# A change to a kernel

A Trainium2 kernel in Tile. Each change is traced through the code before it is run; then its result is given, and at the end why.

## The inputs

From the reference program:

~~~python
D_MODEL = 1024
BATCH = 1
SEQ = 1024
DEPTH = 2
CHUNK = 64
Q_BLOCK = 128
N_MIXERS = 2
EPS = 1e-6
A_HEADS = 8
A_LAT = 128
IDX_HEADS = 8
IDX_DIM = 64
TOPK_MAX = 256
A_Q_COLS = A_HEADS * A_LAT
A_IN_COLS = A_Q_COLS + A_LAT + IDX_HEADS * IDX_DIM + IDX_DIM + IDX_HEADS
B_HEADS = D_MODEL // 256
B_DK = D_MODEL // B_HEADS
B_DV = 2 * B_DK
B_IN_COLS = 2 * D_MODEL + 2 * (B_HEADS * B_DV)
ROPE_BASE = 10000.0
D_FF = 2816
CONV_W = 3
N_A = (DEPTH + N_MIXERS - 1) // N_MIXERS
N_B = DEPTH // N_MIXERS
kernel_name = 'hybrid_dsa_retention_convffn'
_drawn_inputs = setup_inputs
def setup_inputs(seed: int = 0) -> dict:
    key = jax.random.key(seed)
    ks = jax.random.split(key, 16)
    def nrm(k, shape, scale):
        return jax.random.normal(k, shape, jnp.float32) * scale
    return {
        'x': nrm(ks[0], (BATCH, SEQ, D_MODEL), 1.0),
        'norm_mix_g': 1.0 + nrm(ks[1], (DEPTH, D_MODEL), 0.02),
        'norm_ffn_g': 1.0 + nrm(ks[2], (DEPTH, D_MODEL), 0.02),
        'a_w_in': nrm(ks[3], (N_A, D_MODEL, A_IN_COLS), D_MODEL ** -0.5),
        'a_q_g': 1.0 + nrm(ks[4], (N_A, A_LAT), 0.02),
        'a_k_g': 1.0 + nrm(ks[5], (N_A, A_LAT), 0.02),
        'a_iq_g': 1.0 + nrm(ks[6], (N_A, IDX_DIM), 0.02),
        'a_ik_g': 1.0 + nrm(ks[7], (N_A, IDX_DIM), 0.02),
        'a_w_out': nrm(ks[8], (N_A, A_Q_COLS, D_MODEL), A_Q_COLS ** -0.5),
        'b_w_in': nrm(ks[9], (N_B, D_MODEL, B_IN_COLS), D_MODEL ** -0.5),
        'b_out_g': 1.0 + nrm(ks[10], (N_B, B_HEADS * B_DV), 0.02),
        'b_w_out': nrm(ks[11], (N_B, B_HEADS * B_DV, D_MODEL), (B_HEADS * B_DV) ** -0.5),
        'f_w_up': nrm(ks[12], (DEPTH, D_MODEL, 2 * D_FF), D_MODEL ** -0.5),
        'f_conv_w': nrm(ks[13], (DEPTH, CONV_W, 2 * D_FF), CONV_W ** -0.5),
        'f_conv_b': nrm(ks[14], (DEPTH, 2 * D_FF), 0.01),
        'f_w_down': nrm(ks[15], (DEPTH, D_FF, D_MODEL), D_FF ** -0.5),
    }
def setup_inputs(seed=0):
    import zlib
    import numpy as np
    out = dict(_drawn_inputs(seed))
    spreads = {}
    factors = {'a_q_g': 8.0,
     'a_k_g': 8.0,
     'a_iq_g': 3.569,
     'a_ik_g': 3.693,
     'b_out_g': 5.844,
     'f_conv_b': 4.841}
    for name, (base, spread) in spreads.items():
        noise = np.random.default_rng([zlib.crc32(name.encode()), seed]).standard_normal(out[name].shape)
        drawn = base * np.exp(spread * noise) if base else spread * noise
        out[name] = __import__('jax').numpy.asarray(drawn.astype(out[name].dtype))
    for name, factor in factors.items():
        out[name] = (out[name] * factor).astype(out[name].dtype)
    return out
~~~

## The kernel

This version passes the check below. Parts that the changes do not touch are left out, as marked.

~~~python
import numpy as np
from contextlib import ExitStack
from concourse import mybir
import concourse.bass as bass
F32 = mybir.dt.float32
F32R = mybir.dt.float32r
F16 = mybir.dt.float16
I32 = mybir.dt.int32
AF = mybir.ActivationFunctionType
ALU = mybir.AluOpType
PSUM = bass.MemoryType.PSUM
DRAM = bass.MemoryType.DRAM
D = 1024
T = 1024
H = 512
# ... lines 16 to 19 left out
TOPK = 256
INADM = -3.0e38
MASKED = -1.0e30
C_GMIX = 0
C_GFFN = 16
# ... lines 25 to 36 left out
AHEAD = 10
LAG = 3
IDX_FROM = 3
class Prog:
    def __init__(self, tc, ins, out):
        self.tc, self.nc, self.ins, self.out = tc, tc.nc, ins, out
    def plan_weights(self, phases):
        i = self.ins
        seq = []
        for ph, a in phases:
            if ph == "inproj":
                seq.append((i["wa_kw"], 576, False))
                seq += [(i["wa_in"][c], 1024, a == 1) for c in [8, 9, 10, 11, 12] + list(range(8))]
# ... lines 50 to 56 stand in the diff
                        seq += [(i["wb_qk"][n * 4 + c], 1024, False) for c in range(4)]
                        seq += [(i["wb_vg"][n, 0, kk], 1024, False) for kk in range(4)]
                    seq += [(i["wb_vg"][n, 1, kk], 1024, False) for kk in range(4)]
                    if n < 3:
                        seq += [(i["wb_qk"][(n + 1) * 4 + c], 1024, False) for c in range(4)]
                        seq += [(i["wb_vg"][n + 1, 0, kk], 1024, False) for kk in range(4)]
                    seq += [(i["wb_out"][n, mm], 1024, False) for mm in range(4)]
        self.wseq, self.wready, self.wpos = seq, [], 0
    def wprep(self):
        src, n, on_pool = self.wseq[len(self.wready)]
        nc = self.nc
        raw = self.wp.tile([128, 1024], F32, tag="raw", bufs=2, name="wraw")
        hi = self.wp.tile([128, 1024], F32R, tag="whi", bufs=3, name="whi")
        lo = self.wp.tile([128, 1024], F32R, tag="wlo", bufs=3, name="wlo")
        nc.sync.dma_start(raw[:, :n], src)
        nc.scalar.activation(hi[:, :n], raw[:, :n], AF.Copy)
        eng = nc.gpsimd if on_pool else nc.vector
        eng.tensor_tensor(lo[:, :n], raw[:, :n], hi[:, :n].bitcast(F32), ALU.subtract)
        self.wready.append((hi, lo))
    def prefetch(self, n):
        while len(self.wready) < n:
            self.wprep()
    def weight(self, ahead=2):
        i = self.wpos
        self.wpos += 1
        while len(self.wready) < min(i + 1 + ahead, len(self.wseq)):
            self.wprep()
        r = self.wready[i]
        self.wready[i] = None
        return r
    def bank(self):
        return self.pp.tile([128, 512], F32, tag="b", name="bank")
# ... lines 89 to 95 stand in the diff
        return self.kon[:, c:c + n]
    def mm3(self, ps, ah, al, bh, bl, first, last):
        mm = self.nc.tensor.matmul
        mm(ps, ah, bh, start=first, stop=False)
        mm(ps, ah, bl, start=False, stop=False)
        mm(ps, al, bh, start=False, stop=last)
    def split_psum(self, hi, lo, ps, scale=None):
        nc = self.nc
        if scale is None:
            i = nc.scalar.activation(hi, ps, AF.Copy)
            j = nc.vector.tensor_tensor(lo, ps, hi.bitcast(F32), ALU.subtract)
        else:
            i = nc.scalar.activation(hi, ps, AF.Copy, scale=scale)
            j = nc.vector.scalar_tensor_tensor(lo, ps, scale, hi.bitcast(F32), op0=ALU.mult, op1=ALU.subtract)
# ... lines 110 to 112 left out
    def bcast(self, r, cols):
        ps = self.bank()
        for j, c in enumerate(cols):
# ... lines 116 to 118 left out
    def gain_split(self, x, gc, slots=None):
# ... lines 120 to 122 left out
        def chunk(k):
            return self.split_psum(hh[:, k], hl[:, k], x[:, k], self.col(gc + k))
        return hh, hl, chunk
    def all_chunks(self, x, gc, slots=None):
        hh, hl, chunk = self.gain_split(x, gc, slots)
        for k in range(8):
            chunk(k)
        return hh, hl
    def square_sum(self, x, k):
        nc = self.nc
        if k == 0:
            self.acc = self.tp.tile([128, 512], F32, tag="acc", bufs=1, name="acc")
            nc.scalar.activation(self.acc, x[:, k], AF.Square)
        else:
            sq = self.tmp()
# ... lines 138 to 149 left out
    def load_x(self, half, pool, tag, between=lambda k: None):
# ... lines 151 to 156 left out
    def later(self, lag, fn):
        self.pend.append((self.nproj + lag, fn))
    def flush(self, upto=None):
        while self.pend and (upto is None or self.pend[0][0] <= upto):
            self.pend.pop(0)[1]()
    def proj_T(self, hh, hl, t0=0, w=None):
        wh, wl = w or self.weight()
        ps = self.bank()
# ... lines 165 to 170 left out
    def in_proj(self, half, hh, hl, steps, also=lambda j, q, qs: None):
        nc = self.nc
        st = lambda i: self.tok[half][i]
        mm = nc.tensor.matmul
        s0 = half * H
        ea = lambda i: self.sel[:, 10 * i:10 * i + 10]
        def sums(ps, e, parts, first, last):
            for i, p in enumerate(parts):
                mm(ps, e, p, start=first and i == 0, stop=last and i == 1)
        def squares(ps):
            n, w = ps.shape
            sq, hi, lo = self.tmp()[:n, :w], self.tmp(F32R)[:n, :w], self.tmp(F32R)[:n, :w]
            nc.scalar.activation(sq, ps, AF.Square)
            nc.scalar.activation(hi, sq, AF.Copy)
            nc.gpsimd.tensor_tensor(lo, sq, hi.bitcast(F32), ALU.subtract)
            return hi, lo
        kct = self.k4.tile([128, 2, 512], F32, tag="k4", name="kct")
# ... lines 188 to 193 left out
        nc.scalar.activation(kt[:72], pk[:72], AF.Copy)
        sqk = squares(pk[:64])
        steps((0, 10)[half])
        pc = self.proj_T(hh, hl)
        nc.scalar.activation(ct, pc, AF.Copy)
# ... lines 199 to 201 left out
        if half == 0:
            self.later(1, lambda: self.mean_square(0))
        self.later(1, lambda: sums(pms[:10], ea(1), sqc, False, False))
        steps((0, 10)[half])
        q0 = 256 if half == 0 else 0
        qs = (self.ogp, self.hp)[half].tile([128, 8, H - q0], F32R, tag=("og", "h")[half], name="qs")
        for j in range(4):
            pq = self.proj_T(hh, hl, q0)
            sq = squares(pq[:, q0:])
            self.later(1, lambda j=j, sq=sq: sums(pms[:10, q0:], ea(2 + j), sq, False, j == 3))
            th, tl = self.tmp(F32R), self.tmp(F32R)
            self.split_psum(th[:, q0:], tl[:, q0:], pq[:, q0:], self.col(C_GQI))
# ... lines 214 to 220 stand in the diff
        def rms():
            pr, pw = self.bank(), self.bank()
            for j in range(4):
                nc.tensor.transpose(pr[:, j * 10:(j + 1) * 10], ms[:10, j * 128:(j + 1) * 128],
                                    self.ident[:10, :10])
                nc.tensor.transpose(pw[:, j * 8:(j + 1) * 8], kt[64:72, j * 128:(j + 1) * 128],
                                    self.ident[64:72, 64:72])
            v = self.small(40)
            vbc = v.rearrange("p (c b) -> p b c", b=4)
            nc.vector.tensor_tensor(vbc, self.kc(K_EPSA, 40).rearrange("p (b c) -> p b c", c=10),
                                    st(0).unsqueeze(2).to_broadcast([128, 4, 10]), ALU.mult)
# ... lines 232 to 234 left out
            nc.vector.scalar_tensor_tensor(
                self.wr[:, half * 4:half * 4 + 4], r[:, 8:].rearrange("p (c b) -> p b c", b=4), 8.0 ** -0.5,
                pw[:, :32].rearrange("p (b c) -> p b c", c=8), op0=ALU.mult, op1=ALU.mult)
            wr = self.wr[:, half * 4:half * 4 + 4]
            nc.vector.tensor_tensor(wr, wr, st(1).unsqueeze(2).to_broadcast([128, 4, 8]), ALU.mult)
        def idx_keys():
            bc = self.bcast(r, range(4))
            t = self.tmp()
            nc.vector.scalar_tensor_tensor(t[:64], kt[:64], self.cols[:64, C_GKI:C_GKI + 1], bc[:64],
                                           op0=ALU.mult, op1=ALU.mult)
            kh, kl = self.KH[:, s0:s0 + H], self.KL[:, s0:s0 + H]
            nc.scalar.activation(kh[:64], t[:64], AF.Copy)
# ... lines 247 to 249 left out
        def keys():
            bc = self.bcast(r, range(4, 8))
            t = self.tmp()
            nc.vector.scalar_tensor_tensor(t, ct, self.col(C_GK), bc, op0=ALU.mult, op1=ALU.mult)
            nc.scalar.activation(self.kTh[:, s0:s0 + H], t, AF.Copy)
            nc.vector.tensor_tensor(self.kTl[:, s0:s0 + H], t, self.kTh[:, s0:s0 + H].bitcast(F32), ALU.subtract)
            pv = self.bank()
            for j in range(4):
                nc.tensor.transpose(pv[:, j * 128:(j + 1) * 128], ct[:, j * 128:(j + 1) * 128], self.ident)
            for j in range(4):
                o = s0 + j * 128
                self.split_psum(self.cSh[:, o:o + 128], self.cSl[:, o:o + 128], pv[:, j * 128:(j + 1) * 128],
# ... lines 262 to 268 stand in the diff
        for j in range(8):
            pq = self.proj_T(hh, hl)
            steps((2, 6)[half])
            also(j, q, qs)
            sq = squares(pq)
            nc.scalar.activation(q[:, j], pq, AF.Copy, scale=self.col(C_GQ))
            def ssq(j=j, sq=sq):
                if j == 0:
                    pmq.append(self.bank())
                sums(pmq[0][:8], self.sel[:, 60 + 8 * j:68 + 8 * j], sq, j == 0, j == 7)
            self.later(1, ssq)
        def rms_q_copy():
            pmq.append(self.tmp())
            nc.scalar.activation(pmq[1][:8], pmq[0][:8], AF.Copy)
        def rms_q():
            ms = pmq[1]
            pr = self.bank()
            for j in range(4):
                nc.tensor.transpose(pr[:, j * 8:(j + 1) * 8], ms[:8, j * 128:(j + 1) * 128], self.ident[:8, :8])
            v = self.small(32)
            nc.vector.scalar_tensor_tensor(v.rearrange("p (b c) -> p b c", c=8),
                                           st(0).unsqueeze(2).to_broadcast([128, 4, 8]), 128 * EPS,
                                           pr[:, :32].rearrange("p (b c) -> p b c", c=8),
                                           op0=ALU.mult, op1=ALU.add)
            self.rsqrt(self.sq[:, half * 4:half * 4 + 4].rearrange("p b c -> p (b c)"), v, 32)
        self.later(1, rms_q_copy)
        self.later(2, rms_q)
        return q, qs
    @staticmethod
    def segs(L):
        if L <= 512:
            return [(0, L)]
        a = 512 if L - 512 >= 256 else 384
        return [(0, a), (a, L - a)]
    def indexer(self, b, qs, t0, masks):
        nc = self.nc
        L = 128 * (b + 1)
        o = 128 * ((b * (b + 1) - 6) // 2)
        masks[b] = sc = self.sc[:, o:o + L]
        for h in range(8):
            for (o, n) in self.segs(L):
                ps = self.bank()
                nc.tensor.matmul(ps[:, :n], qs[:, h, t0:t0 + 128], self.KH[:, o:o + n], start=True, stop=False)
                nc.tensor.matmul(ps[:, :n], qs[:, h, t0:t0 + 128], self.KL[:, o:o + n], start=False, stop=True)
                rl = self.tmp()
                nc.scalar.activation(rl[:, :n], ps[:, :n], AF.Relu)
                w = self.wr[:, b, h:h + 1]
                if h == 0:
                    nc.vector.tensor_scalar(sc[:, o:o + n], rl[:, :n], w, None, op0=ALU.mult)
                else:
                    nc.vector.scalar_tensor_tensor(sc[:, o:o + n], rl[:, :n], w, sc[:, o:o + n],
                                                   op0=ALU.mult, op1=ALU.add)
# ... lines 321 to 376 stand in the diff
        if g == 0:
            t0 = (b % 4) * 128
            qh = self.k4.tile([128, 8, 128], F32R, tag="k4", name="qh")
            ql = self.k4.tile([128, 8, 128], F32R, tag="k4", name="ql")
            qb = q[:, :, t0:t0 + 128]
            nc.scalar.activation(qh, qb, AF.Copy)
            nc.gpsimd.tensor_tensor(ql, qb, qh.bitcast(F32), ALU.subtract)
            self.qhl = (qh, ql)
        qh, ql = self.qhl
# ... lines 386 to 422 stand in the diff
        po = self.bank()
        def values(j, th, tl):
            self.mm3(po, self.cSh[:, j * 128:(j + 1) * 128], self.cSl[:, j * 128:(j + 1) * 128], th, tl,
                     j == 0, j == nk - 1)
        last = []
        for j in range(nk):
            pt = self.bank()
            for i in range(4):
                nc.tensor.transpose(pt[:, i * 128:(i + 1) * 128], lg[:, i, j * 128:(j + 1) * 128], self.ident)
            th, tl = self.tmp(F32R), self.tmp(F32R)
            self.split_psum(th, tl, pt)
            if len(last) == LAG:
                values(*last.pop(0))
            last.append((j, th, tl))
            yield
        for w in last:
            values(*w)
        pov = po.rearrange("p (h t) -> p h t", t=128)
        self.split_psum(oth[:, 4 * g:4 * g + 4, t0:t0 + 128], otl[:, 4 * g:4 * g + 4, t0:t0 + 128], pov)
        yield
    def out_proj(self, half, oth, otl, also=lambda m: None):
        nc = self.nc
        x = self.load_x(half, self.xp, "x")
        for m in range(8):
            ps = self.proj_T(oth, otl)
            nc.vector.tensor_tensor(x[:, m], x[:, m], ps, ALU.add)
            self.square_sum(x, m)
            nc.sync.dma_start(self.xd[0][half][m], x[:, m])
            also(m)
        return x
    def rotary(self, hh, hl, oh, ol, keep=None):
# ... lines 454 to 457 left out
        for d, (a, b, op) in enumerate(((p0, p1, ALU.subtract), (p1, p0, ALU.add))):
            u, v = keep[:, d] if keep is not None else self.tmp(), self.tmp()
            nc.vector.tensor_tensor(u, a, cos, ALU.mult)
            nc.vector.tensor_tensor(v, b, sin, ALU.mult)
            nc.vector.tensor_tensor(u, u, v, op)
            nc.scalar.activation(oh[:, d], u, AF.Copy)
            nc.vector.tensor_tensor(ol[:, d], u, oh[:, d].bitcast(F32), ALU.subtract)
    def tok_proj(self, hh, hl):
        ps = [self.bank() for _ in range(4)]
        for kk in range(4):
            wh, wl = self.weight()
            for j in range(4):
                for k2 in range(2):
                    k = kk * 2 + k2
                    w_h, w_l = wh[:, k2 * 512:(k2 + 1) * 512], wl[:, k2 * 512:(k2 + 1) * 512]
                    a, b = hh[:, k, j * 128:(j + 1) * 128], hl[:, k, j * 128:(j + 1) * 128]
                    self.mm3(ps[j], a, b, w_h, w_l, k == 0, k == 7)
        return ps
# ... lines 476 to 484 stand in the diff
            nc.vector.tensor_tensor(r2, tok(1), tok(1), ALU.mult)
            for dst, c, w in ((kn, K_A, r2), (kz, K_Z, r2), (ke, K_EG, tok(0))):
                nc.vector.tensor_tensor(dst, self.kc(c, 16).rearrange("p (n j) -> p n j", j=4),
                                        w.unsqueeze(1).to_broadcast([128, 4, 4]), ALU.mult)
        self.later(2, scales)
        self.cs = self.l1.tile([128, 2, 512], F32, tag="cs", name="cs")
        nc.sync.dma_start(self.cs, self.ins["cossin"][half])
        def qk_proj(n):
            qh = self.l1.tile([128, 2, 512], F32R, tag="qh", name="qh1")
            ql = self.l1.tile([128, 2, 512], F32R, tag="ql", name="ql1")
            self.rotary(hh, hl, qh, ql)
            kh = self.l1.tile([128, 2, 512], F32R, tag="kh", name="kh1")
            kl = self.l1.tile([128, 2, 512], F32R, tag="kl", name="kl1")
            kf = self.l1.tile([128, 2, 512], F32, tag="kf", name="kf") if half == 0 else None
            self.rotary(hh, hl, kh, kl, kf)
            return qh, ql, kh, kl, kf
        def v_proj():
            v = self.ogp.tile([128, 2, 4, 512], F32R, tag="og", name="v")
            for j, ps in enumerate(self.tok_proj(hh, hl)):
                self.split_psum(v[:, 0, j], v[:, 1, j], ps)
            return v[:, 0], v[:, 1]
        nxt = qk_proj(0)
        nxtv = v_proj()
        for n in range(4):
            qh, ql, kh, kl, kf = nxt
            vh, vl = nxtv
            sT = []
            for i in range(4):
# ... lines 513 to 519 left out
                sh = self.l1.tile([128, 512 - 128 * i], F32R, tag=f"th{i}", name=f"sTh{i}")
                sl = self.l1.tile([128, 512 - 128 * i], F32R, tag=f"tl{i}", name=f"sTl{i}")
                a = kn[:, n, i:i + 1]
                t = self.tmp()
                nc.vector.scalar_tensor_tensor(t[:, :128], ps[:, o:o + 128], a, self.kc(K_CAUS, 128),
                                               op0=ALU.mult, op1=ALU.mult)
                nc.scalar.activation(sh[:, :128], t[:, :128], AF.Copy)
# ... lines 527 to 544 left out
            for j in range(4):
# ... lines 546 to 555 left out
                sq = self.tmp()
                ss = self.small(1)
                nc.scalar.activation(sq, ps, AF.Square, accum_out=ss)
                ms = self.small(1)
# ... lines 560 to 579 left out
            if n < 3:
                nxt = qk_proj(n + 1)
# ... lines 582 to 607 left out
    def normaliser(self, x, gc, half):
        rbc = self.tp.tile([128, 512], F32, tag="rbc", bufs=1, name="rbc")
        self.nc.scalar.activation(rbc, self.bcast(self.tok[half][1], range(4)), AF.Copy)
        def chunk(k):
# ... lines 612 to 623 left out
    def add(self, o, a, b, op=ALU.add):
        self.nc.vector.tensor_tensor(o, a, b, op)
    def up_raw(self, l, c):
        raw = self.wp.tile([128, 1024], F32, tag="raw", bufs=2, name="wraw")
        self.nc.sync.dma_start(raw, self.ins["wf_up"][l, c])
        return raw
    def halves(self, raw, hi=None, lo=None):
        hi = self.wp.tile([128, 1024], F32R, tag="whi", bufs=3, name="whi") if hi is None else hi
# ... lines 632 to 634 left out
    def prep_b(self, l, c, raw, s3, own=None):
        add = self.add
        rb = self.up_raw(l, NFF + c)
        a11, a12, a21, a22 = raw[:, :512], raw[:, 512:], rb[:, :512], rb[:, 512:]
        t3 = s3.tile([128, 512], F32, tag="t3", name="t3")
        add(t3, a11, a21, ALU.subtract)
        add(a21, a21, a22)
        s1, a22 = self.halves(rb, *(own or ()))
        add(a11, rb[:, :512], a11, ALU.subtract)
        add(a12, a12, a11, ALU.subtract)
        s2, s4 = self.halves(raw)
        hi, lo = (s3.tile([128, 512], F32R, tag=t, name=t) for t in ("whi3", "wlo3"))
        return s1, s2, self.halves(t3, hi, lo)[0], s4, a22
    def first_inputs(self, x0):
        B = [self.hp.tile([128, 2, 4, 512], F32R, tag="h", name=n) for n in ("B11", "B21")]
        def chunks():
            for t, o in zip(B, (0, 4)):
                for k in (0, 2):
                    self.split(self.two(t, 0, k), self.two(t, 1, k), self.two(x0, o + k))
                    yield
        return B, chunks()
    def first_products(self, cs, B):
        nc = self.nc
        def out(ps, c, i):
            t = self.tmp()
            nc.scalar.activation(t, ps, AF.Copy)
            nc.sync.dma_start(self.pd[i][c], t)
        last = None
        for c in list(cs) + [None]:
            cur = None
            if c is not None:
                hi, lo = self.weight()
                a = self.bank()
                self.product(a, (hi[:, :512], lo[:, :512]), B[0], True, False)
                out(a, c, 0)
                cur = c, a, (hi[:, 512:], lo[:, 512:])
                yield
            if last:
                self.product(last[1], last[2], B[1], False, True)
# ... lines 674 to 680 stand in the diff
            chunk(k)
# ... lines 682 to 687 stand in the diff
            add(t2, x1[:, 4 + k], x0[:, k], ALU.subtract)
            self.split(T2[:, 0, k], T2[:, 1, k], t2)
            add(x0[:, 4 + k], x0[:, 4 + k], t2, ALU.subtract)
        for k in (0, 2):
            self.split(two(T4, 0, k), two(T4, 1, k), two(x0, 4 + k))
        for k in (0, 2):
            self.split(two(B22, 0, k), two(B22, 1, k), two(x1, 4 + k))
        for k in (0, 2):
            add(two(x1, k), two(x1, 4 + k), two(x1, k), ALU.subtract)
            self.split(two(T3, 0, k), two(T3, 1, k), two(x1, k))
        return T1, T2, T4, B22, T3
    def conv(self, l, c, ct, u):
        nc = self.nc
        w = lambda j: self.col(C_CONV + (l * 44 + c) * 4 + j)
        nc.scalar.activation(u, ct, AF.Identity, bias=w(3), scale=w(2))
        nc.vector.scalar_tensor_tensor(u[:, 1:], ct[:, :1023], w(1), u[:, 1:], op0=ALU.mult, op1=ALU.add)
        nc.vector.scalar_tensor_tensor(u[:, 2:], ct[:, :1022], w(0), u[:, 2:], op0=ALU.mult, op1=ALU.add)
    def ffn_first(self, x, tt, s3):
        nc, add = self.nc, self.add
# ... lines 707 to 714 stand in the diff
            c, a, a22, p1, (ca, cb, ua, ub) = p
            self.product(a, a22, T4, False, True)
            add(cb[:, :512], a, p1)
            self.conv(0, c, ca, ua)
            nc.scalar.activation(ua, ua, AF.Silu)
            nc.sync.dma_start(self.ud[0][0][c], ua)
            if late(c):
# ... lines 722 to 725 left out
        for c in range(NFF):
            s1, s2, s3_, s4, a22 = nxt
# ... lines 728 to 733 left out
            self.product(d, s1, T1, True, False)
# ... lines 735 to 739 left out
            self.product(a, s2, T2, True, False)
            u2 = self.tmp()
            add(u2, a, p1)
            self.product(d, s4, B22, False, True)
            add(ca[:, 512:], d, u2)
            if c + 1 < NFF:
                own = self.hp.tile([128, 2, 1024], F32R, tag="h", name="wb")
                nxt = self.prep_b(0, c + 1, self.up_raw(0, c + 1), s3, (own[:, 0], own[:, 1]))
            self.product(a, s3_, T3, False, False)
# ... lines 749 to 751 left out
        return self.down(0, tt, late)
    def ffn_whole(self, l, x):
        nc, add = self.nc, self.add
        x0, x1 = x
        two = self.two
        pre_n = PRE[l]
        def prep_a(c):
            raw = self.up_raw(l, c)
            return raw, self.halves(raw)
        def first(wa, keep=None):
            a, e = self.bank(), self.bank()
            self.product(a, wa[0], B11, True, False)
            p1 = self.tmp()
            nc.scalar.activation(p1, a, AF.Copy)
            self.product(e, wa[1], B21, True, True)
# ... lines 767 to 770 left out
        chunk = self.normaliser(x0, C_GFFN + 8 * l, 0)
        for k in range(8):
            chunk(k)
        yield
        (B11, B21), ch = self.first_inputs(x0)
        for _ in ch:
            pass
        wa = [prep_a(0)]
        yield
        pre = [first(wa[0][1])]
        tt, s3 = yield
        wa += [prep_a(c) for c in range(1, pre_n)]
        pre.append(first(wa[1][1]))
        self.mean_square(1)
# ... lines 785 to 792 stand in the diff
            ca, cb, ua, ub = (cu[c % 2][:, i] for i in range(4))
            if pre:
                a, c11 = pre.pop(0)
                nc.scalar.activation(ca[:, :512], c11, AF.Copy)
            else:
                a, _ = first(wn, ca[:, :512])
            d = self.bank()
            self.product(d, s1, T1, True, False)
            p5 = self.tmp()
            nc.scalar.activation(p5, d, AF.Copy)
            self.product(a, s2, T2, False, False)
            u2 = self.tmp()
            nc.scalar.activation(u2, a, AF.Copy)
            f = self.bank()
            self.product(f, a22, T4, True, True)
            p4 = self.tmp()
            nc.scalar.activation(p4, f, AF.Copy)
            self.product(d, s4, B22, False, True)
            add(ca[:, 512:], d, u2)
            self.product(a, s3_, T3, False, True)
            add(cb[:, :512], a, p4)
            add(cb[:, 512:], a, p5)
            if c + 1 < NFF:
                raw, wn = prep_a(c + 1) if c + 1 >= pre_n else (self.up_raw(l, c + 1), None)
                nxt = self.prep_b(l, c + 1, raw, s3)
# ... lines 818 to 822 left out
        self.down(l, tt, lambda c: False)
    def down(self, l, tt, late):
        nc, add = self.nc, self.add
# ... lines 826 to 828 left out
        def dn(i):
            g0, n, m = todo[i]
            raw = self.wp.tile([128, 1024], F32, tag="raw", bufs=2, name="wraw")
            nc.sync.dma_start(raw[:, :n * 128], self.ins["wf_dn"][l, m][:, g0 * 128:(g0 + n) * 128])
            hi = self.wp.tile([128, 1024], F32R, tag="whi", bufs=3, name="whi")
# ... lines 834 to 872 left out
        hs = None
        ahead = []
        for i, (g0, n, m) in enumerate(todo):
# ... lines 876 to 879 left out
            if m == 0 and not final:
                ahead = list(range(g0 + n, g0 + n + groups[i // 8 + 1][1]))
            if m >= 2 and ahead:
                gate(ahead.pop(0))
            if l == 0 and final:
                if m == 0:
                    hs = self.gain_split(y[0], C_GMIX + 8)
# ... lines 887 to 902 left out
    def run(self):
        nc, tc = self.nc, self.tc
        self.pend, self.nproj, self.tok = [], 0, [None, None]
        self.plan_weights([("inproj", 0), ("inproj", 1), ("outproj", 0), ("up", (0, NFF - PRE[0])), ("outproj", 1),
                           ("up", (NFF - PRE[0], NFF))])
        with ExitStack() as es:
# ... lines 909 to 927 left out
            self.sq = cp.tile([128, 8, 8], F32, name="sq")
# ... lines 929 to 935 left out
            with tc.tile_pool(name="og0", bufs=2, reuse_waits="tile") as self.ogp, \
                    tc.tile_pool(name="l0", bufs=1, reuse_waits="tile") as l0, \
                    tc.tile_pool(name="k4", bufs=4, reuse_waits="tile") as self.k4:
                self.KH = self.k4.tile([128, 1024], F32R, tag="k4", name="KH")
                self.KL = self.k4.tile([128, 1024], F32R, tag="k4", name="KL")
                for n in ("kTh", "kTl", "cSh", "cSl"):
                    setattr(self, n, l0.tile([128, 1024], F32R, name=n))
                m3 = l0.tile([128, 384], F32, name="m3")
                masks = {0: m3[:, 128:384], 1: m3[:, 0:256]}
                gens = []
                def steps(n):
                    for _ in range(n):
                        while gens:
                            try:
                                next(gens[0])
                                gens.append(gens.pop(0))
                                break
                            except StopIteration:
                                gens.pop(0)
                def get_ot():
                    if not ot:
                        ot.append(self.ogp.tile([128, 8, 512], F32R, tag="og", name="oth"))
                        ot.append(self.ogp.tile([128, 8, 512], F32R, tag="og", name="otl"))
                    return ot
                ot = []
                self.prefetch(1)
                nc.sync.dma_start(self.cols, self.ins["cols"])
                x0 = self.load_x(0, self.ogp, "og", lambda k: self.prefetch(2) if k == 4 else None)
# ... lines 964 to 967 left out
                h0 = self.gain_split(x0, C_GMIX, ((self.xp, "x"), (self.hp, "h")))
                for k in range(8):
                    ins = h0[2](k)
                with tc.issue_after(ins[0].ins), tc.issue_after(ins[1].ins):
                    for k in range(8):
                        self.square_sum(x0, k)
                self.prefetch(PF)
                x1 = self.load_x(1, l0, "sc")
                nc.sync.dma_start(m3, self.ins["m3"])
                h1 = self.gain_split(x1, C_GMIX, ((self.ogp, "og"), (self.hp, "h")))
                def ahead():
                    for k in range(8):
                        h1[2](k)
                        yield
                    for k in range(8):
# ... lines 983 to 1011 stand in the diff
                for k in range(8):
                    chunk(k)
                B, ch = self.first_inputs(x[0])
# ... lines 1015 to 1021 stand in the diff
                B, ch = self.first_inputs(x[0])
                x[1] = self.out_proj(1, *ot, lambda m: next(ch, None))
                for i, _ in enumerate(self.first_products(range(NFF - PRE[0], NFF), B)):
                    if i == 2:
                        self.mean_square(1)
            pools = lambda: (tc.tile_pool(name="T", bufs=5, reuse_waits="tile"),
                             tc.tile_pool(name="s3", bufs=1, reuse_waits="tile"))
            tt, s3 = pools()
            self.plan_weights([("ret", 0), ("ret", 1)])
            with tt as tt, s3 as s3:
                x, h = self.ffn_first(x, tt, s3)
            with tc.tile_pool(name="og1", bufs=2, reuse_waits="tile") as self.ogp, \
                    tc.tile_pool(name="l1", bufs=1, reuse_waits="tile") as self.l1:
# ... lines 1035 to 1040 left out
                self.later(1, lambda: self.mean_square(0))
                self.retention(0, x[0], h, None, second)
                self.later(1, lambda: self.mean_square(0))
                last = self.ffn_whole(1, x)
                self.retention(1, x[1], None, last)
            tt, s3 = pools()
            with tt as tt, s3 as s3:
                for _ in iter(lambda: last.send((tt, s3)), None):
                    pass
def constants():
# ... lines 1051 to 1066 left out
    for n in range(4):
        lg = np.log1p(-2.0 ** (-5.0 - n))
# ... lines 1069 to 1081 left out
def layout(x, norm_mix_g, norm_ffn_g, a_w_in, a_q_g, a_k_g, a_iq_g, a_ik_g, a_w_out,
# ... lines 1083 to 1085 left out
    def stat(w):
        k, m = w.shape
        return c(w.reshape(k // 128, 128, m // 128, 128).transpose(2, 1, 0, 3).reshape(m // 128, 128, k))
    wa = a_w_in[0]
# ... lines 1090 to 1127 left out
~~~

## The check

Each version is built for the chip and then run in the instruction-level simulator with its race detector on. The run must end, and the outputs must be finite and agree with the reference within bounds. A version can fail by a data race, a semaphore race, a deadlock, NaN or inf, wrong values, a read of memory that it has not written, or a refusal by the build. The simulator fills memory that was never written with NaN and refuses most reads of bytes that still belong to an earlier tile. Tile gives a tile its slot at its first write; tiles of one tag take their slots in the order in which the code first writes them, while other ready work may be reordered; a deadlock over slots is found when the kernel is built.

## Change 1, to the kernel above

~~~diff
--- before.py
+++ after.py
@@ -50,7 +50,7 @@
             elif ph == "outproj":
                 seq += [(i["wa_out"][m], 1024, a == 0) for m in range(8)]
             elif ph == "up":
-                seq += [(i["wf_up"][0, c], 1024, True) for c in range(*a)]
+                seq += [(i["wf_up"][0, c], 1024, False) for c in range(*a)]
             elif ph == "ret":
                 for n in range(4):
                     if n == 0:
@@ -89,7 +89,7 @@
     def tmp(self, dt=F32):
         return self.tp.tile([128, 512], dt, tag="t2", name="t2")
     def small(self, n, dt=F32):
-        return self.sp.tile([128, n], dt, tag=f"s{n}", bufs=6 if n <= 8 else 2, name=f"s{n}")
+        return self.sp.tile([128, n], dt, tag=f"s{n}", bufs=10 if n <= 2 else 6 if n <= 8 else 2, name=f"s{n}")
     def col(self, c):
         return self.cols[:, c:c + 1]
     def kc(self, c, n=1):
@@ -214,7 +214,7 @@
             for (dst, src) in ((qs[0:64, 2 * j], th[0:64, q0:]), (qs[64:128, 2 * j], tl[0:64, q0:]),
                                (qs[0:64, 2 * j + 1], tl[64:128, q0:]), (qs[64:128, 2 * j + 1], th[64:128, q0:])):
                 nc.sync.dma_start(dst.bitcast(F32), src.bitcast(F32))
-            steps((2, 10)[half])
+            steps((3, 10)[half])
         ms, r = self.tmp(), self.small(40)
         def rms_copy():
             nc.scalar.activation(ms[:10], pms[:10], AF.Copy)
@@ -262,7 +262,7 @@
                                 st(1)[:, j:j + 1])
         self.later(1, rms_copy)
         self.later(2, rms)
-        self.later((4, 3)[half], idx_keys)
+        self.later(3, idx_keys)
         self.later(5, keys)
         q = self.xp.tile([128, 8, 512], F32, tag="x", name="q")
         pmq = []
@@ -321,56 +321,73 @@
             if h == 7:
                 nc.vector.memset(sc[0:64, L - 64:], INADM)
             yield
-    def topk(self, scs, scratch):
-        V = self.nc.vector
+    def topk(self, tag, scs, near, far):
+        nc = self.nc
+        V = nc.vector
         B = len(scs)
         Ls = [sc.shape[1] for sc in scs]
-        sml = lambda n, dt=F32: self.stat.tile([128, B], dt, tag=f"k{n}{B}", name=f"tk{n}")
+        sml = lambda n, dt=F32: self.stat.tile([128, B], dt, tag=f"k{n}{tag}", name=f"tk{n}")
         cnt, need = sml("c"), sml("n")
-        best, bit, thr = sml("s", I32), sml("b", I32), sml("t", I32)
+        bit, thr = sml("b", I32), sml("t", I32)
         t = thr.bitcast(F32)
         def count(of, op):
-            for b in range(B):
-                V.tensor_scalar(scratch[:, 0, :Ls[b]], scs[b], of(b), None, op0=op, op1=ALU.add,
-                                accum_out=cnt[:, b:b + 1])
-                yield
-        yield from count(lambda b: 0.0, ALU.is_ge)
-        V.tensor_scalar(best, cnt, TOPK - 0.5, -1.0, op0=ALU.is_lt, op1=ALU.mult)
-        V.tensor_scalar(thr, best, 1 << 30, None, op0=ALU.bitwise_xor)
+            nc.gpsimd.tensor_scalar(far[:, :Ls[1]], scs[1], of(1), 1.0, op0=op, op1=ALU.mult)
+            nc.scalar.activation(far[:, :Ls[1]], far[:, :Ls[1]], AF.Copy, accum_out=cnt[:, 1:2])
+            V.tensor_scalar(near[:, :Ls[0]], scs[0], of(0), None, op0=op, op1=ALU.add, accum_out=cnt[:, 0:1])
+        count(lambda b: 0.0, ALU.is_ge)
+        yield
+        V.tensor_scalar(bit, cnt, TOPK - 0.5, -1.0, op0=ALU.is_lt, op1=ALU.mult)
+        V.tensor_scalar(thr, bit, 1 << 30, None, op0=ALU.bitwise_xor)
         for k in range(30, -1, -1):
-            yield from count(lambda b: t[:, b:b + 1], ALU.is_ge)
-            V.tensor_scalar(bit, cnt, TOPK - 0.5, float(1 << k), op0=ALU.is_ge, op1=ALU.mult)
-            V.scalar_tensor_tensor(thr, bit, (1 << k) >> 1, best, op0=ALU.bitwise_xor, op1=ALU.bitwise_xor)
-            V.tensor_tensor(best, best, bit, ALU.bitwise_xor)
-        yield from count(lambda b: t[:, b:b + 1], ALU.is_gt)
+            count(lambda b: t[:, b:b + 1], ALU.is_ge)
+            yield
+            V.tensor_scalar(bit, cnt, TOPK - 0.5, float(1 << k), op0=ALU.is_lt, op1=ALU.mult)
+            V.scalar_tensor_tensor(thr, bit, (1 << k) >> 1, thr, op0=ALU.bitwise_xor, op1=ALU.bitwise_xor)
+        count(lambda b: t[:, b:b + 1], ALU.is_gt)
+        yield
         V.tensor_scalar(need, cnt, -1.0, float(TOPK), op0=ALU.mult, op1=ALU.add)
-        for b in range(B):
-            nth, eq = scratch[:, 0, :Ls[b]], scratch[:, 1, :Ls[b]]
-            V.tensor_scalar(eq, scs[b], t[:, b:b + 1], None, op0=ALU.is_equal)
+        rank = near, far
+        if max(Ls) > 512:
+            r = self.k4.tile([128, 2, 1024], F16, tag="k4", name="rank")
+            rank = r[:, 0], r[:, 1]
+        for b in (0, 1):
+            nth, eq = rank[0][:, :Ls[b]], rank[1][:, :Ls[b]]
+            nc.gpsimd.tensor_scalar(eq, scs[b], t[:, b:b + 1], 1.0, op0=ALU.is_equal, op1=ALU.mult)
             V.tensor_tensor_scan(nth, eq, eq, 0.0, ALU.add, ALU.max)
             yield
             V.scalar_tensor_tensor(eq, nth, need[:, b:b + 1], eq, op0=ALU.is_le, op1=ALU.mult)
             yield
             V.scalar_tensor_tensor(scs[b], scs[b], t[:, b:b + 1], eq, op0=ALU.is_gt, op1=ALU.add)
-            V.tensor_scalar(scs[b], scs[b], -1.0, -MASKED, op0=ALU.add, op1=ALU.mult)
+            nc.scalar.activation(scs[b], scs[b], AF.Copy, bias=MASKED, scale=-MASKED)
             yield
     def attention(self, blocks, q, masks, get_ot):
         items = [(b, g) for b in blocks for g in range(2)]
-        nxt = self.att_probs(*items[0], q, masks)
-        for _ in nxt:
+        lgs = []
+        def probs():
+            for b, g in items:
+                yield from self.att_probs(b, g, q, masks)
+                lgs.append(self.lg)
+        ahead = probs()
+        for _ in range(5):
+            next(ahead)
             yield
+        made = 5
         for n, (b, g) in enumerate(items):
-            lg = self.lg
-            ahead = self.att_probs(*items[n + 1], q, masks) if n + 1 < len(items) else iter(())
+            while len(lgs) <= n:
+                if next(ahead, 0) == 0:
+                    break
+                made += 1
             nk = b + 1
-            done = 0
-            for j, _ in enumerate(self.att_values(b, g, lg, *get_ot())):
-                while done < 5 and done * (nk + 1) < AHEAD * (j + 1):
+            upto = 5 * min(n + 1 + (2 if b < 3 else 1), len(items))
+            done, m0 = 0, made
+            for j, _ in enumerate(self.att_values(b, g, lgs[n], *get_ot())):
+                while made < upto and (made - m0) * (nk + 1) < AHEAD * (j + 1):
                     next(ahead, None)
-                    done += 1
+                    made += 1
                 yield
-            for _ in ahead:
-                pass
+            while made < 5 * min(n + 2, len(items)):
+                next(ahead, None)
+                made += 1
     def att_probs(self, b, g, q, masks):
         nc = self.nc
         L, nk, mask = max(256, 128 * (b + 1)), b + 1, masks[b]
@@ -386,37 +403,44 @@
         if b >= 4:
             lg = self.hp.tile([128, 4, L], F32, tag="h", name="lg")
         else:
-            if b == 0 and g == 0:
+            if b != 1 and g == 0:
                 self.lg2 = self.hp.tile([128, 2, 4, 512], F32, tag="h", name="lg2")
             o = 256 if b == 1 else 0
             lg = self.lg2[:, g, :, o:o + L]
         self.lg = lg
-        last = None
-        def normalise(i, sm):
-            rs = self.small(1)
-            nc.vector.reciprocal(rs, sm)
-            nc.gpsimd.tensor_scalar(lg[:, i, :nk * 128], lg[:, i, :nk * 128], rs, 1.0, op0=ALU.mult, op1=ALU.mult)
-        for i in range(4):
+        def scores(i, ms):
             h = 4 * g + i
-            mx = []
-            for (o, n) in self.segs(L):
+            last = INADM
+            for (o, n), m in zip(self.segs(L), ms):
                 ps = self.bank()
                 self.mm3(ps[:, :n], qh[:, h], ql[:, h], self.kTh[:, o:o + n], self.kTl[:, o:o + n], True, True)
-                m = self.small(1)
-                nc.vector.tensor_tensor_reduce(lg[:, i, o:o + n], ps[:, :n], mask[:, o:o + n], 1.0,
-                                               mx[-1] if mx else INADM, ALU.add, ALU.max, m)
-                mx.append(m)
-            s = self.sq[:, b, h:h + 1]
-            nm = self.small(1)
-            nc.vector.scalar_tensor_tensor(nm, mx[-1], -1.0, s, op0=ALU.mult, op1=ALU.mult)
-            sm = self.small(1)
-            nc.scalar.activation(lg[:, i], lg[:, i], AF.Exp, bias=nm, scale=s, accum_out=sm)
-            if last:
-                normalise(*last)
-            last = (i, sm)
-            yield
-        normalise(*last)
-        yield
+                nc.vector.tensor_tensor_reduce(lg[:, i, o:o + n], ps[:, :n], mask[:, o:o + n], 1.0, last,
+                                               ALU.add, ALU.max, m)
+                last = m
+        def probs(hs, mx):
+            n = len(hs)
+            s = self.sq[:, b, 4 * g + hs[0]:4 * g + hs[0] + n]
+            nm, sm, rs = self.small(n), self.small(n), self.small(n)
+            nc.vector.scalar_tensor_tensor(nm, mx, -1.0, s, op0=ALU.mult, op1=ALU.mult)
+            for j, i in enumerate(hs):
+                nc.scalar.activation(lg[:, i], lg[:, i], AF.Exp, bias=nm[:, j:j + 1], scale=s[:, j:j + 1],
+                                     accum_out=sm[:, j:j + 1])
+            return lambda: (nc.vector.reciprocal(rs, sm), [nc.gpsimd.tensor_scalar(
+                lg[:, i, :nk * 128], lg[:, i, :nk * 128], rs[:, j:j + 1], 1.0, op0=ALU.mult, op1=ALU.mult)
+                for j, i in enumerate(hs)])
+        group = 2 if b >= 4 else 1
+        last = lambda: None
+        for i in range(4):
+            if i % group == 0:
+                mx = [self.small(group) for _ in self.segs(L)]
+            scores(i, [m[:, i % group:i % group + 1] for m in mx])
+            if i % group == group - 1:
+                now = probs(list(range(i + 1 - group, i + 1)), mx[-1])
+                last()
+                last = now
+            yield 1
+        last()
+        yield 1
     def att_values(self, b, g, lg, oth, otl):
         nc = self.nc
         nk, t0 = b + 1, (b % 4) * 128
@@ -476,9 +500,9 @@
     def retention(self, half, x, h=None, then=None, also=lambda n: None):
         nc = self.nc
         hh, hl = h or self.all_chunks(x, C_GMIX + 8)
-        kz = self.stat.tile([128, 4, 4], F32, tag="kz", name="kz")
-        kn = self.stat.tile([128, 4, 4], F32, tag="kn", name="kn")
-        ke = self.stat.tile([128, 4, 4], F32, tag="ke", name="ke")
+        kz = self.l1.tile([128, 4, 4], F32, tag="kz", name="kz")
+        kn = self.l1.tile([128, 4, 4], F32, tag="kn", name="kn")
+        ke = self.l1.tile([128, 4, 4], F32, tag="ke", name="ke")
         tok = lambda i: self.tok[half][i]
         def scales():
             r2 = self.small(4)
@@ -674,7 +698,7 @@
                 out(last[1], last[0], 1)
                 yield
             last = cur
-    def second_inputs(self, x0, x1, tt, chunk):
+    def second_inputs(self, x0, x1, tt, chunk, after):
         two, add = self.two, self.add
         T1, T2, T4, B22, T3 = [tt.tile([128, 2, 4, 512], F32R, tag="T", name=n) for n in ("T1", "T2", "T4", "B22", "T3")]
         for k in (0, 2):
@@ -682,6 +706,7 @@
             chunk(k + 1)
             add(two(x0, k), two(x1, k), two(x0, k), ALU.subtract)
             self.split(two(T1, 0, k), two(T1, 1, k), two(x0, k))
+        after()
         for k in range(4):
             chunk(4 + k)
             t2 = self.tmp()
@@ -707,8 +732,10 @@
         x0, x1 = x
         chunk = self.normaliser(x1, C_GFFN, 1)
         late = lambda c: c >= DOWN[0][0][0][1]
-        nxt = self.prep_b(0, 0, self.up_raw(0, 0), s3)
-        T1, T2, T4, B22, T3 = self.second_inputs(x0, x1, tt, chunk)
+        nxt = []
+        T1, T2, T4, B22, T3 = self.second_inputs(x0, x1, tt, chunk, lambda: nxt.append(
+            self.prep_b(0, 0, self.up_raw(0, 0), s3)))
+        nxt = nxt[0]
         cu = [self.xp.tile([128, 4, 1024], F32, tag="x", name="cu") for _ in range(2)]
         held = None
         def finish(p):
@@ -785,8 +812,10 @@
         pre.append(first(wa[2][1]))
         chunk = self.normaliser(x1, C_GFFN + 8 * l, 1)
         pre += [first(w) for _, w in wa[3:]]
-        nxt = self.prep_b(l, 0, wa[0][0], s3)
-        T1, T2, T4, B22, T3 = self.second_inputs(x0, x1, tt, chunk)
+        nxt = []
+        T1, T2, T4, B22, T3 = self.second_inputs(x0, x1, tt, chunk, lambda: nxt.append(
+            self.prep_b(l, 0, wa[0][0], s3)))
+        nxt = nxt[0]
         cu = [self.xp.tile([128, 4, 1024], F32, tag="x", name="cu") for _ in range(2)]
         for c in range(NFF):
             s1, s2, s3_, s4, a22 = nxt
@@ -983,29 +1012,31 @@
                         self.square_sum(x1, k)
                         yield
                 gens.append(ahead())
-                q0, qs0 = self.in_proj(0, *h0[:2], steps)
-                steps(100)
-                self.sc = l0.tile([128, 4224], F32, tag="sc", name="sc")
-                for b in (2, 3):
-                    for _ in self.indexer(b, qs0, (b - 2) * 128, masks):
-                        pass
-                    self.flush(self.nproj + b - 1)
+                near = l0.tile([128, 1024], F16, name="near")
+                far = [l0.tile([128, n], F16, name=f"far{n}") for n in (768, 896)]
+                def index(blocks):
+                    idx = []
+                    def also(j, q, qs):
+                        if j == IDX_FROM:
+                            if blocks[0] == 2:
+                                steps(100)
+                                self.sc = l0.tile([128, 4224], F32, tag="sc", name="sc")
+                            idx.append((None for b in blocks
+                                        for _ in self.indexer(b, qs, (b - blocks[0]) * 128, masks)))
+                        if j >= IDX_FROM:
+                            for _ in range(-(-8 * len(blocks) // (8 - IDX_FROM))):
+                                next(idx[0], None)
+                    return also
+                q0, qs0 = self.in_proj(0, *h0[:2], steps, index((2, 3)))
                 self.mean_square(1)
-                scratch = l0.tile([128, 2, 1024], F16, name="scratch")
-                gens.append(self.topk([masks[2], masks[3]], scratch))
-                idx = []
-                def index(j, q, qs):
-                    if j == IDX_FROM:
-                        idx.append((None for b in (4, 5, 6, 7) for _ in self.indexer(b, qs, (b - 4) * 128, masks)))
-                    if j >= IDX_FROM:
-                        for _ in range(-(-32 // (8 - IDX_FROM))):
-                            next(idx[0], None)
-                q1, qs1 = self.in_proj(1, *h1[:2], steps, index)
+                gens.append(self.topk("a", [masks[3], masks[2]], near, far[0]))
+                q1, qs1 = self.in_proj(1, *h1[:2], steps, index((4, 5, 6, 7)))
                 steps(200)
-                gens.append(self.topk([masks[b] for b in (4, 5, 6, 7)], scratch))
+                gens.append(self.topk("b", [masks[4], masks[5]], near, far[0]))
+                gens.append(self.topk("c", [masks[7], masks[6]], near, far[1]))
                 for _ in self.attention(range(4), q0, masks, get_ot):
-                    steps(1)
-                x[0] = self.out_proj(0, *ot, lambda m: steps(5))
+                    pass
+                x[0] = self.out_proj(0, *ot, lambda m: steps(2))
                 ot.clear()
                 self.mean_square(0)
                 chunk = self.normaliser(x[0], C_GFFN, 0)
@@ -1015,7 +1046,7 @@
                 for _ in ch:
                     pass
                 for _ in self.first_products(range(NFF - PRE[0]), B):
-                    steps(3)
+                    steps(2)
                 steps(200)
                 for _ in self.attention(range(4, 8), q1, masks, get_ot):
                     pass
~~~

### Trace

1. Hunks in order.
 - `plan_weights`: the "up" weights' low halves go from the Pool to DVE.
 - `small`: tags `s1`, `s2` get 10 slots.
 - `in_proj`: three steps per `qs` trip in half 0; `idx_keys` goes from lag 4 to lag 3 in half 0.
 - `topk`: counts split over Pool, ACT and DVE; `best` dropped; `near`/`far`; a `rank` tile in `k4`; the final mask on ACT.
 - `attention`/`att_probs`: one generator running up to two items ahead, new `lg2` tiles, maxima and sums in pairs for b >= 4.
 - `retention`: `kz`, `kn`, `ke` move to `l1`.
 - `second_inputs`: `prep_b` runs after the T1 loop.
 - `run`: the half-0 indexer moves inside `in_proj`; three topk generators.

2. Weights and `small`. Only `eng` changes, and `lo` has the same operands. Every request for n <= 2 gets the same 10, so one tag never sees two counts.

3. Does `steps(3)` start the second `acc` too early? `ahead()` yields eight times for `h1` chunks; `square_sum(x1, 0)` is the ninth step. Trips j=0,1,2 reach 3, 6, 9, so it falls at the end of j=2. `self.later(1, lambda: self.mean_square(0))` is due one projection after that of `pc`, so it is emitted by j=1's `proj_T`, whichever side of the increment the unseen flush sits. The old `acc` has been read when `self.acc` is rebound.

4. Is `KH` written when the half-0 indexer starts? Let N be the projection count after the `qs` loop. `rms` is due N+2 and `idx_keys` N+3. `also(j, q, qs)` with j=3 runs after the fourth projection, count N+4. Queue entries ahead of `idx_keys` have smaller dues, so nothing blocks it. `wr` comes from `rms`. The last `qs` DMAs are emitted earlier. Half 1 already ran lag 3 against `IDX_FROM` 3.

5. `self.sc` shares tag "sc" with x1 in one-buffer `l0`. Its first write follows `steps(100)`, which drains `ahead()`; every reader of x1 precedes it in code. No slot cycle.
 Indexer count: 2 blocks give 16 yields, and 5 trips of ceil(16/5)=4 give 20; half 1 has 32 yields against 5×7=35. Both are exhausted, so all masks exist before `topk`. `t0` is (b-2)*128 within 256 columns, or (b-4)*128 within 512.

6. The removed `self.flush(self.nproj + b - 1)` emitted the last `ssq`, `rms_q_copy` and `rms_q`. These now stay queued with dues +1, +1, +2 and go out at the first projections of `in_proj(1)`. They close over half 0's `pmq` and `st`. The only reader of their `self.sq`, attention, comes much later. The `pmq` bank lives a little longer, released by an already queued copy.
 While `keys` (N+5) heads the queue, `ssq` entries hold `hi`/`lo` tmps, three pairs at j=3. Half 1 has the same queue and a longer indexer over the same tag, so that demand is not new.

7. `topk` arithmetic. First, `bit` = 0 or -1, `thr = bit ^ 2^30`. At trip k, `thr` holds the prefix with bit k tried. If cnt >= 256, `bit`=0 and thr becomes thr ^ 2^(k-1): trial kept. If fewer, `bit`=2^k undoes it. k=30: toggles 2^29. k=15: toggles 2^14. k=0: `(1<<0)>>1` = 0, so `thr` is the final value. Starting from -1, XOR still undoes the flip. Equal to the old `best`.

8. Count operands. The Pool writes 0/1 in F16 to `far`, ACT copies in place and sums to F32 `cnt[:, 1:2]`. The Trainium skill says the ScalarE accumulator adds fp32 results along the free dimension; at most 896, exact. DVE writes `cnt[:, 0:1]`; `bit` reads both, and Tile tracks those accesses. All operands are SBUF, so the Pool's lack of a PSUM port is no obstacle. The Trainium skill does not list the compare ops the Pool accepts; `tensor_scalar` with a pointer and 1.0 stood there already with mult.
 Sizes: "a" near 512 of 1024, far 384 of 768; "b" near 640, far 768 of 768; "c" near 1024, far 896 of 896. All fit. During "a" ranking `eq=far[:, :512]` also fits.

9. Do "b" and "c" corrupt each other through shared `near`? In `count`, `near` is write-only scratch with its result in `cnt`. For ranking, where data survives a yield, `max(Ls)` is 768 and 1024, so each takes its own `rank`. Generator "a" ranks in `near`/`far`, but `steps(200)` drains its roughly 39 yields before "b" starts. Ranks up to 1024 are exact in F16.
 Mask: after the DVE line each entry is 0 or 1; ACT gives `1e30*v - 1e30`, exactly 0 or -1e30, with equal magnitudes in one fused step.

10. Can `rank` deadlock `k4`? It is 2×1024×2 = 4096 bytes, the tag's size. Attention over blocks 0–3 no longer steps generators, so both ranks are written after the last `qh`/`ql` readers in code. `KH`/`KL` have no later readers either. Two ranks need two of four slots, and both end before block 4's `qh`, since about 78 yields are well under the final `steps(200)`.

11. Attention indices. Each item yields 5, eight items 40. Five initial `next` calls finish item 0 but stop before `lgs.append`; `while len(lgs) <= n` makes one more call, appending lgs[0] and starting item 1, made=6. n=0: `upto`=15. n=4 (b=2,g=0): `upto`=35, reaching (3,0). n=7: made=40, the next call exhausts the generator after the append and breaks. The normalisation precedes the fifth yield, and `made >= 5(n+1)` on entry to `att_values`, so values never precede it.

12. `lg2`: blocks 0 and 1 share a tile at columns 0:256 and 256:512; blocks 2 and 3 each take a new one. Block 2's starts while (1,0) is being read; block 3's starts at n=4, after (1,1)'s values. Two live tiles at most, and no reader of the tile to be replaced comes later. The two B tiles, live together, show at least two `hp` slots. `lg` for b>=4 stays at n and n+1. `qh`/`ql` change only after the previous block's last scores.

13. Pairs for b >= 4: `mx` is one [128,2] tile per segment; columns 0 and 1 are written by i and i+1 before `nm` reads both. Segment 1 takes the segment 0 column as its seed, as before. `s` is `sq[:, b, 4g+hs0 : +2]`, matching heads. Live `s2` tiles: two `mx`, `nm`, two `sm`, `rs`, with 10 slots. `rs` is first written in the deferred lambda, before its Pool readers.

14. `kz`, `kn`, `ke` in `l1`: `scales` writes them through `later(2)`, and the half-0 code precedes half 1's with one buffer. Some readers are left out; the printed order shows no reader after replacement.
 `after()`: nothing in the T1 loop uses `raw`, `whi` or `t3`; the lambda appends before `nxt = nxt[0]`.

15. Space: `near`+`far` 5376 bytes against 4096, plus a few hundred in small tags. The total cannot be formed.

16. No printed line yields a certain fault. The riskiest new access is `rank` in `k4` across interleaved "b" and "c", closed by the attention loop's `pass` and the final `steps(200)`. Residual doubt lies with Pool compare legality and space. The forecast is a pass.

Verdict before the run: it passes the check (chance of passing: 83 in 100).

### Result

The version passed the check. It also gave the right result on a Trainium2 chip.

## Why change 1 passed

A near version deadlocked:

~~~text
DeadlockException: Deadlock detected!
Tile far_357 (needed by I-3130, InstTensorScalarPtr from kernel.py::334) is waiting for a slot of tag 'far' (without tag= or offset=, a tile's tag is its name) of pool 'l0' (bufs=1); all of that tag's slots are held by far_356.
Tile x_5570 (needed by I-5571, InstDMACopy from kernel.py::155) is waiting for a slot of tag 'x' (without tag= or offset=, a tile's tag is its name) of pool 'x' (bufs=2); all of that tag's slots are held by q_1613, x_3075.
Tile qh_4861 (needed by I-4863, InstActivation from kernel.py::395) is waiting for a slot of tag 'k4' of pool 'k4' (bufs=4); all of that tag's slots are held by qh_4398, qh_4593, ql_4399, ql_4594.
[cut]
~~~

From that version to this one:

~~~diff
--- before.py
+++ after.py
@@ -90,5 +90,5 @@
         return self.tp.tile([128, 512], dt, tag="t2", name="t2")
     def small(self, n, dt=F32):
-        return self.sp.tile([128, n], dt, tag=f"s{n}", bufs=6 if n <= 8 else 2, name=f"s{n}")
+        return self.sp.tile([128, n], dt, tag=f"s{n}", bufs=10 if n <= 2 else 6 if n <= 8 else 2, name=f"s{n}")
     def col(self, c):
         return self.cols[:, c:c + 1]
@@ -347,6 +347,10 @@
         yield
         V.tensor_scalar(need, cnt, -1.0, float(TOPK), op0=ALU.mult, op1=ALU.add)
+        rank = near, far
+        if max(Ls) > 512:
+            r = self.k4.tile([128, 2, 1024], F16, tag="k4", name="rank")
+            rank = r[:, 0], r[:, 1]
         for b in (0, 1):
-            nth, eq = near[:, :Ls[b]], far[:, :Ls[b]]
+            nth, eq = rank[0][:, :Ls[b]], rank[1][:, :Ls[b]]
             nc.gpsimd.tensor_scalar(eq, scs[b], t[:, b:b + 1], 1.0, op0=ALU.is_equal, op1=ALU.mult)
             V.tensor_tensor_scan(nth, eq, eq, 0.0, ALU.add, ALU.max)
@@ -497,7 +501,7 @@
         nc = self.nc
         hh, hl = h or self.all_chunks(x, C_GMIX + 8)
-        kz = self.stat.tile([128, 4, 4], F32, tag="kz", name="kz")
-        kn = self.stat.tile([128, 4, 4], F32, tag="kn", name="kn")
-        ke = self.stat.tile([128, 4, 4], F32, tag="ke", name="ke")
+        kz = self.l1.tile([128, 4, 4], F32, tag="kz", name="kz")
+        kn = self.l1.tile([128, 4, 4], F32, tag="kn", name="kn")
+        ke = self.l1.tile([128, 4, 4], F32, tag="ke", name="ke")
         tok = lambda i: self.tok[half][i]
         def scales():
@@ -1010,5 +1014,5 @@
                 gens.append(ahead())
                 near = l0.tile([128, 1024], F16, name="near")
-                far = [l0.tile([128, n], F16, name="far") for n in (768, 1024)]
+                far = [l0.tile([128, n], F16, name=f"far{n}") for n in (768, 896)]
                 def index(blocks):
                     idx = []
~~~

The scratch of the two top-k generators that run in turn could most easily have broken. `gens` alternates "b" (`near, far[0]`) and "c" (`near, far[1]`), so `far[0]` is still needed after "c" first writes `far[1]`. Both must hold a slot at once. `name=f"far{n}"` gives the tags `far768` and `far896`, one slot each in `l0`.

The near version named both `"far"`. Its message names the pair: `far_357`, needed by I-3130, waits for tag 'far' (bufs=1), held by `far_356`. That slot is freed only after the last access of "b".

Likely the cycle closes through `near`: each count of "b" rewrites it after a count of "c", and "c" cannot form its next threshold while its `far` count is stuck. The waits for `x_5570` and `qh_4861` are likely consequences.

The rule comes from the message and Tile's tag rule: without `tag=` or `offset=`, the name is the tag, and a tag's tiles share `bufs` slots. A near version with only the names split is not run; there the ranks of "c" would also overwrite those of "b" in `near` before "b" reads them, which the separate `rank` tiles prevent.

The trace in hindsight. Step 8 checked the lengths, "far 768 of 768" and "far 896 of 896"; steps 9 and 10 treated the overlap of "b" and "c" through `near` and `rank`. None asked which tag each `far` tile gets, the point the near version's deadlock turns on, so the reasons cover part of the risk. Steps 9 and 10 do close the overwriting of ranks and the `k4` slots.

The pass settles step 8's doubt about Pool compares and step 15's about space. Steps 3, 4 and 6 leaned on the unseen flush in `proj_T`; step 14 on unseen readers of `kz` and an unseen `chunk`.

To carry over. When a list builds several tiles in a pool with one buffer and generators that run in turn use them together, check that each tile's name or tag differs, as well as its length.
